# A change to a kernel

A Trainium2 kernel in Tile for eight cores. Each change is traced through the code before it is run; then its result is given, and at the end why.

## The inputs

From the reference program:

~~~python
D_MODEL = 1024
BATCH = 1
SEQ = 1024
DEPTH = 1
MEM_LEN = 256
HG_HEADS = 4
HG_DK = 128
HG_DV = 128
HG_WIDTH = HG_HEADS * HG_DV
HG_CHUNK = 64
SG_GROUPS = 4
SG_DIM = 128
SG_WIDTH = SG_GROUPS * SG_DIM
SG_CHUNK = 128
MIX_WIDTH = HG_WIDTH + SG_WIDTH
IN_WIDTH = 4 * HG_WIDTH + 2 * SG_WIDTH
X_HEADS = 4
X_HEAD_DIM = D_MODEL // X_HEADS
D_FF = 2816
ALPHA = (2.0 * DEPTH) ** 0.25
BETA = (8.0 * DEPTH) ** -0.25
LN_EPS = 1e-5
kernel_name = "hybrid_hgrn2_sgu_macaron_deepnorm"
_drawn_inputs = setup_float32
def setup_float32(seed: int = 0) -> dict:
    key = jax.random.key(0)
    ks = iter(jax.random.split(key, 48))
    L = DEPTH
    def nrm(shape, scale):
        return jax.random.normal(next(ks), shape, jnp.float32) * scale
    def gain(shape):
        return 1.0 + nrm(shape, 0.05)
    def bias(shape):
        return nrm(shape, 0.01)
    d_in = D_MODEL ** -0.5
    f_in = D_FF ** -0.5
    return {
        "x": nrm((BATCH, SEQ, D_MODEL), 1.0),
        "mem": nrm((BATCH, MEM_LEN, D_MODEL), 1.0),
        "ffn1_w_gate": nrm((L, D_MODEL, D_FF), d_in),
        "ffn1_w_up": nrm((L, D_MODEL, D_FF), d_in),
        "ffn1_w_down": nrm((L, D_FF, D_MODEL), f_in * BETA),
        "ln1_g": gain((L, D_MODEL)),
        "ln1_b": bias((L, D_MODEL)),
        "w_in": nrm((L, D_MODEL, IN_WIDTH), d_in),
        "hg_lb_logits": nrm((DEPTH + 1, HG_HEADS, HG_DK), 0.5),
        "hg_norm_g": gain((L, HG_DV)),
        "sg_ln_g": gain((L, SG_GROUPS, SG_DIM)),
        "sg_ln_b": bias((L, SG_GROUPS, SG_DIM)),
        "sg_w_s": nrm((L, SG_GROUPS, SG_CHUNK, SG_CHUNK), SG_CHUNK ** -0.5),
        "sg_b_s": gain((L, SG_GROUPS, SG_CHUNK)),
        "w_out": nrm((L, MIX_WIDTH, D_MODEL), (MIX_WIDTH ** -0.5) * BETA),
        "ln2_g": gain((L, D_MODEL)),
        "ln2_b": bias((L, D_MODEL)),
        "mem_ln_g": gain((L, D_MODEL)),
        "mem_ln_b": bias((L, D_MODEL)),
        "xa_w_q": nrm((L, D_MODEL, D_MODEL), d_in),
        "xa_w_k": nrm((L, D_MODEL, D_MODEL), d_in),
        "xa_w_v": nrm((L, D_MODEL, D_MODEL), d_in * BETA),
        "xa_w_o": nrm((L, D_MODEL, D_MODEL), d_in * BETA),
        "ln3_g": gain((L, D_MODEL)),
        "ln3_b": bias((L, D_MODEL)),
        "ffn2_w_gate": nrm((L, D_MODEL, D_FF), d_in),
        "ffn2_w_up": nrm((L, D_MODEL, D_FF), d_in),
        "ffn2_w_down": nrm((L, D_FF, D_MODEL), f_in * BETA),
        "ln4_g": gain((L, D_MODEL)),
        "ln4_b": bias((L, D_MODEL)),
    }
def setup_float32(seed=0):
    import zlib
    import numpy as np
    out = dict(_drawn_inputs(seed))
    spreads = {}
    factors = {'ln1_b': 4.805,
     'hg_norm_g': 5.016,
     'sg_ln_g': 7.085,
     'sg_ln_b': 30.206,
     'sg_b_s': 5.238,
     'ln2_b': 5.637,
     'mem_ln_g': 8.0,
     'mem_ln_b': 41.0,
     'ln3_b': 5.657,
     'ln4_b': 5.86}
    for name, (base, spread) in spreads.items():
        noise = np.random.default_rng([zlib.crc32(name.encode()), seed]).standard_normal(out[name].shape)
        drawn = base * np.exp(spread * noise) if base else spread * noise
        out[name] = __import__('jax').numpy.asarray(drawn.astype(out[name].dtype))
    for name, factor in factors.items():
        out[name] = (out[name] * factor).astype(out[name].dtype)
    return out
def setup_inputs():
    return {k: jnp.asarray(v).astype(jnp.bfloat16) for k, v in setup_float32(0).items()}
~~~

## The kernel

This version passes the check below. Parts that the changes do not touch are left out, as marked.

~~~python
import numpy as np
from concourse import bass, mybir
from concourse.libnrt import PhysicalAddress, get_dma_mask_from_physical, logical_to_physical_core_id
F32 = mybir.dt.float32
BF16 = mybir.dt.bfloat16
U16 = mybir.dt.uint16
AF = mybir.ActivationFunctionType
OP = mybir.AluOpType
AX = mybir.AxisListType
P = 128
KB = 8
KORD = (4, 5, 6, 0, 7, 1, 2, 3)
D = 1024
ALPHA = 2.0 ** 0.25
EPS = 1e-5
EPS_R = EPS / (ALPHA * ALPHA)
BIG = 1e34
def input_shard_spec():
    tok2 = ("core_a", "core_b")
    all8 = ("core_a", "core_b", "hbm")
    return {
        "x": (None, tok2, None),
# ... lines 23 to 31 left out
def kernel(tc, ins, outs):
    nc = tc.nc
    V, A, T, G, S = nc.vector, nc.scalar, nc.tensor, nc.gpsimd, nc.sync
    out = outs[0]
    before = np.zeros((8 * P, 8), np.float32)
# ... lines 37 to 40 left out
    with ExitStack() as st:
        cst = st.enter_context(tc.tile_pool(name="cst", bufs=1))
        wp = st.enter_context(tc.tile_pool(name="wp", bufs=10))
        act = st.enter_context(tc.tile_pool(name="act", bufs=1))
        rot = st.enter_context(tc.tile_pool(name="rot", bufs=2))
        pmm = st.enter_context(tc.tile_pool(name="pmm", bufs=4, space=bass.MemoryType.PSUM))
        py = st.enter_context(tc.tile_pool(name="py", bufs=1, space=bass.MemoryType.PSUM))
        ptr = st.enter_context(tc.tile_pool(name="ptr", bufs=2, space=bass.MemoryType.PSUM))
        def mm_bank(shape, dt=F32):
            return pmm.tile(shape, dt, tag="mm", name="mm")
        def tr_bank(shape):
            return ptr.tile(shape, BF16, tag="tr", name="tr")
        def ybank():
            return [py.tile([P, 512], F32, tag=f"y{h}", name=f"y{h}") for h in range(2)]
        COLS = ((0, 512), (512, 896), (896, 1024))
        def ypieces(y, z):
            return [y[0][:], y[1][:, 0:384], z[:, 0:P]]
        fz = cst.tile([P, 512], BF16, name="fz")
        V.memset(fz[:], 0.0)
        def fill(n):
            ps = mm_bank([P, 512])
            for i in range(n):
                m = T.matmul(ps[:], lhsT=fz[:, 0:P], rhs=fz[:], start=True, stop=True)
                if i == 0:
                    tc.keep_in_program_order(m)
        part_mine = act.tile([P, D], BF16, name="part_mine")
        part_recv = act.tile([P, D], BF16, name="part_recv")
        kv_mine = act.tile([P, 512], BF16, name="kv_mine")
        kv_all = act.tile([P, 8, 512], BF16, name="kv_all")
        be_mine = act.tile([P, 4], F32, name="be_mine")
        be_all = act.tile([P, 8, 4], F32, name="be_all")
        st_mine = act.tile([P, 512], BF16, name="st_mine")
        st_all = act.tile([P, 8, 512], BF16, name="st_all")
        o_mine = act.tile([P, D], BF16, name="o_mine")
        o_all = act.tile([P, 7, D], BF16, name="o_all")
        cc = st.enter_context(tc.collective(
            replica_groups=[list(range(8))],
            shared_outs=[part_recv[:], kv_all[:], be_all[:], st_all[:], o_all[:]], sems=14))
        s_part, s_kv, s_be, s_st, s_h3, s_part2, *s_o = cc.sems
        region = [None]
        def order(*engines):
            if region[0] is not None:
                region[0].__exit__(None, None, None)
            region[0] = tc.manual_schedule(engines=set(engines)) if engines else None
            if engines:
                region[0].__enter__()
        PE, ACT, DVE, POOL = (mybir.EngineType.PE, mybir.EngineType.Activation, mybir.EngineType.DVE,
                              mybir.EngineType.Pool)
        order(PE)
        xin = [act.tile([P, D], BF16, tag="tmp", bufs=8, name="xin") for _ in range(2)]
# ... lines 91 to 94 left out
        issued, depth = [], 3
        def load(out, in_):
            d = S.dma_start(out=out, in_=in_)
            if len(issued) >= depth:
                tc.add_manual_dep(d.ins, issued[-depth].ins.name, mybir.DependencyInfo(
                    mybir.DependencyClass.Sync, mybir.DependencyReason.DATA), reason="pace")
            issued.append(d)
        def wtile():
            return wp.tile([P, 4096], BF16, tag="w", name="w")
        wg, wu, wd = ins["ffn1_w_gate"], ins["ffn1_w_up"], ins["ffn1_w_down"]
        f1_gu = []
        for p in range(6):
# ... lines 107 to 109 left out
            for j, w in enumerate((wg, wu)):
                for k0, k1 in (((0, 4), (4, 8)) if p == 0 else ((0, 8),)):
                    load(out=tv[:, j, k0:k1, 0:n],
                         in_=w[0, k0 * P:k1 * P, p * 256:p * 256 + n].rearrange("(k p) n -> p k n", p=P))
            f1_gu.append(tv)
            if p == 2:
                memt = act.tile([P, 2, D], BF16, tag="m6", name="memt")
                load(out=memt[:], in_=ins["mem"][0].rearrange("(b p) d -> p b d", p=P))
        def load_rows(w, r0, nb):
            t = wtile()
            tv = t[:].rearrange("p (b n) -> p b n", b=4)
            for b0 in range(0, nb, 2):
                b1 = min(b0 + 2, nb)
                load(out=tv[:, b0:b1, :],
                     in_=w[r0 + b0 * P:r0 + b1 * P, :].rearrange("(b p) n -> p b n", p=P))
            return tv
        def load_cols(w, c0, n):
            t = wtile()
            tv = t[:].rearrange("p (k n) -> p k n", k=KB)
            for k0 in (0, 4):
                load(out=tv[:, k0:k0 + 4, 0:n],
                     in_=w[k0 * P:(k0 + 4) * P, c0:c0 + n].rearrange("(k p) n -> p k n", p=P))
            return tv
# ... lines 133 to 137 left out
        sgw = act.tile([P, 4, P], BF16, name="sgw")
# ... lines 139 to 143 left out
        w_v = load_cols(w_in, 2560, 512)
        w_u = load_cols(w_in, 2048, 512)
        w_g = load_cols(w_in, 1536, 512)
        w_o = [load_rows(ins["w_out"][0], b * 512, 4) for b in range(2)]
        depth = 2
        w_xq = [load_cols(ins["xa_w_q"][0], b * 512, 512) for b in range(2)]
        depth = 3
        w_xo = [load_rows(ins["xa_w_o"][0], b * 512, 4) for b in range(2)]
        f2 = []
# ... lines 153 to 157 left out
        ident = cst.tile([P, P], BF16, name="ident")
        G.memset(ident[:], 0.0)
        G.affine_select(out=ident[:], in_=ident[:], compare_op=OP.not_equal, fill=1.0, base=0,
                        pattern=[[-1, P]], channel_multiplier=1)
        tri = cst.tile([P, P], BF16, name="tri")
        G.memset(tri[:], 1.0)
        G.affine_select(out=tri[:], in_=tri[:], compare_op=OP.is_ge, fill=0.0, base=0,
                        pattern=[[1, P]], channel_multiplier=-1)
        ones = cst.tile([P, P], BF16, name="ones")
        G.memset(ones[:], 1.0)
        epsr = cst.tile([P, 2], F32, name="epsr")
        G.memset(epsr[:], EPS_R)
        mhalf = cst.tile([P, 4], F32, name="mhalf")
        G.memset(mhalf[:], -0.5)
        segm = cst.tile([P, 4, P], F32, name="segm")
        G.memset(segm[:], 1.0)
        G.memset(segm[:, :, 0:1], 0.0)
        rows = cst.tile([P, P], BF16, name="rows")
        G.memset(rows[:], 0.0)
# ... lines 177 to 193 left out
        bsb = act.tile([P, 4, P], BF16, name="bsb")
        G.dma_start(out=bsb[:].rearrange("p g c -> p (g c)"),
                    in_=ins["sg_b_s"][0].rearrange("g c -> (g c)").unsqueeze(0).to_broadcast([P, 512]))
        ln4r = cst.tile([1, 2, D], BF16, name="ln4r")
        G.dma_start(out=ln4r[:, 0, :], in_=ins["ln4_g"][0:1, :])
        G.dma_start(out=ln4r[:, 1, :], in_=ins["ln4_b"][0:1, :])
        ln4 = cst.tile([P, 2, D], BF16, name="ln4")
        pid_g = G.partition_id()
        bef = cst.tile([P, 8], F32, name="bef")
        G.dma_start(out=bef[:], in_=before_t[bass.ds(pid_g * P, P), :])
        xT = act.tile([P, KB, 256], BF16, tag="x4", name="xT")
# ... lines 205 to 207 left out
        for b in range(2):
            for hf in range(2):
# ... lines 210 to 214 left out
                else:
                    A.copy(out=xT[:, 4:8, bass.ds(off_a[1 - b] * P, P)], in_=tp[:])
            fill(2)
        def ln_stats(y, eps):
            stt = rot.tile([P, 3, 6], F32, tag="bst", name="bst")
            for i, t in enumerate(y):
                V.bn_stats(out=stt[:, i, :], in_=t)
            mv = rot.tile([P, 2], F32, tag="mv", name="mv")
            V.bn_aggr(out=mv[:], in_=stt[:, 0:len(y), :].rearrange("p a b -> p (a b)"))
            rs = rot.tile([P, 2], F32, tag="rs", name="rs")
            V.tensor_scalar(out=mv[:, 1:2], in0=mv[:, 1:2], scalar1=eps, scalar2=None, op0=OP.add)
            G.tensor_tensor(out=rs[:, 0:1], in0=mv[:, 1:2], in1=mhalf[:, 0:1], op=OP.pow)
            G.tensor_scalar(out=rs[:, 1:2], in0=mv[:, 0:1], scalar1=rs[:, 0:1], scalar2=-1.0,
                            op0=OP.mult, op1=OP.mult)
            return mv, rs
        def ln_norm(y, mv, rs):
            n = rot.tile([P, D], BF16, tag="nrm", bufs=3, name="nrm")
            c = 512
            for t in y[1:]:
                w = t.shape[-1]
                V.tensor_scalar(out=n[:, c:c + w], in0=t, scalar1=mv[:, 0:1], scalar2=rs[:, 0:1],
                                op0=OP.subtract, op1=OP.mult)
                c += w
            A.activation(out=n[:, 0:512], in_=y[0], func=AF.Identity, scale=rs[:, 0:1], bias=rs[:, 1:2])
            return n
        def ln_out(n, gn, bn, dst, c0=0, dve=True):
            for hf in (1, 0):
                tp = tr_bank([P, 4, P])
                for k in range(4):
                    kk = hf * 4 + k
                    T.transpose(tp[:, k, :], n[:, kk * P:(kk + 1) * P], ident[:])
                for k in range(4):
                    kk = hf * 4 + k
                    if hf == 0 or not dve:
                        A.activation(out=dst[:, kk, c0:c0 + P], in_=tp[:, k, :], func=AF.Identity,
                                     scale=pc(gn, kk), bias=pc(bn, kk))
                    else:
                        V.tensor_scalar(out=dst[:, kk, c0:c0 + P], in0=tp[:, k, :], scalar1=pc(gn, kk),
                                        scalar2=pc(bn, kk), op0=OP.mult, op1=OP.add)
        def ln_T(y, eps, gn, bn, dst, which):
            n = ln_norm(y, *ln_stats(y, eps))
            fill(5)
            bc = []
            for hf in range(2):
                ps = mm_bank([P, 512])
                m = T.matmul(ps[:], lhsT=ones[0:1, :], rhs=ln4r[:, which, hf * 512:hf * 512 + 512], start=True, stop=True)
                tc.keep_in_program_order(m)
                bc.append(ps)
            fill(2)
            ln_out(n, gn, bn, dst)
            for hf in range(2):
                A.copy(out=ln4[:, which, hf * 512:hf * 512 + 512], in_=bc[hf][:])
        hT = act.tile([P, 11, 256], BF16, tag="h7", name="hT")
        h1T = act.tile([P, KB, P], BF16, tag="hres", bufs=2, name="h1T")
        mT = act.tile([P, KB, 256], BF16, name="mT")
        mem_n = []
        for p in range(6):
            if p == 3:
                order(PE, ACT, DVE)
                prm = cst.tile([P, P], F32, name="prm")
                tp = tr_bank([P, 4, P])
                T.transpose(tp[:, 0, :], rows[:], ident[:])
                V.tensor_copy(out=prm[:], in_=tp[:, 0, :])
                def pc(nm, i):
                    return prm[:, col[nm] + i:col[nm] + i + 1]
            if p in (3, 4):
                my = [memt[:, p - 3, 0:512], memt[:, p - 3, 512:1024]]
                mem_n.append(ln_norm(my, *ln_stats(my, EPS)))
            if p > 3:
                ln_out(mem_n[p - 4], "mem_ln_g", "mem_ln_b", mT, (p - 4) * P)
            nb = 2 if p < 5 else 1
            gp = mm_bank([P, 2, 256])
            up = mm_bank([P, 2, 256])
            for dst, j in ((gp, 0), (up, 1)):
                for b in range(nb):
# ... lines 290 to 292 left out
            sg = rot.tile([P, 2, 256], F32, tag="sg", name="sg")
# ... lines 294 to 296 left out
        kt = act.tile([P, 4, 4, P], BF16, tag="m6", name="kt")
        sc = act.tile([P, 4, P], BF16, name="sc")
        G.memset(kt[:], 0.0)
        G.memset(sc[:], 0.0)
        lb = cst.tile([P, 3, 4], F32, name="lb")
        lo = col["hg_lb_logits"]
        V.tensor_tensor(out=lb[:, 1, :], in0=prm[:, lo + 4:lo + 8], in1=prm[:, lo:lo + 4], op=OP.subtract)
        A.activation(out=lb[:, 2, :], in_=lb[:, 1, :], func=AF.Exp)
        V.tensor_scalar(out=lb[:, 2, :], in0=lb[:, 2, :], scalar1=1.0, scalar2=None, op0=OP.add)
        V.reciprocal(out=lb[:, 0, :], in_=lb[:, 2, :])
        V.tensor_scalar(out=lb[:, 1, :], in0=lb[:, 0, :], scalar1=-1.0, scalar2=1.0, op0=OP.mult, op1=OP.add)
        V.tensor_scalar(out=lb[:, 2, :], in0=lb[:, 1, :], scalar1=-1.0, scalar2=None, op0=OP.mult)
        sgl = act.tile([P, 4], F32, name="sgl")
        V.tensor_scalar(out=sgl[:], in0=prm[:, col["sg_ln_g"]:col["sg_ln_g"] + 4], scalar1=1.0 / ALPHA, scalar2=None,
                        op0=OP.mult)
        def ffn1_down(dst, hf, c0, first, last):
            for b in range(11):
                T.matmul(dst[:], lhsT=hT[:, b, c0:c0 + P], rhs=f1_d[b // 4][:, b % 4, hf * 512:hf * 512 + 512],
                         start=(first and b == 0), stop=(last and b == 10), skip_group_check=True)
        for hf in range(2):
# ... lines 317 to 320 left out
            else:
                V.tensor_copy(out=part_mine[:, 512:1024], in_=yp[:])
        def to_partner(dst, src, sem):
            for arm in tc.SwitchCoreId([POOL], n=128):
                me = arm.pa.phys
                pa = PhysicalAddress.from_phys(me ^ 1)
                cc.remote_dma(dst, src, remote_sem=sem, pid=pa.pnc, routing_id=pa.rid,
                              dma_engine_mask=get_dma_mask_from_physical(me, me ^ 1))
            cc.wait_inc(sem, 16, acquire=[dst])
        to_partner(part_recv[:], part_mine[:], s_part)
        def residual(dst, c0, c1, src, t0):
            for kk in range(c0 // P, c1 // P):
                T.matmul(dst[:, kk * P - c0:(kk + 1) * P - c0], lhsT=src[:, kk, t0:t0 + P], rhs=ident[:],
                         start=(kk == c0 // P), stop=False, skip_group_check=True)
        def own(dst, c0, c1):
            for b in range(11):
                T.matmul(dst, lhsT=hT[:, b, P:2 * P], rhs=f1_d[b // 4][:, b % 4, c0:c1],
                         start=False, stop=False, skip_group_check=True)
        def add_part(dst, c0, c1):
            T.matmul(dst, lhsT=ident[:], rhs=part_recv[:, c0:c1], start=False, stop=True, skip_group_check=True)
# ... lines 341 to 350 left out
        n1 = ln_norm(y, *ln_stats(y, EPS_R))
        kvp = mm_bank([P, 512])
        for k in range(KB):
            T.matmul(kvp[:, 0:256], lhsT=wkvv[:, 0, k, :], rhs=mT[:, k, :], start=(k == 0), stop=(k == KB - 1))
        for mb in range(2):
            for k in range(KB):
                T.matmul(kvp[:, 256 + mb * P:256 + (mb + 1) * P], lhsT=mT[:, k, mb * P:(mb + 1) * P],
                         rhs=wkvv[:, 1, k, :], start=(k == 0), stop=(k == KB - 1))
        wT = act.tile([P, 4, P], BF16, name="wT")
        tp = tr_bank([P, 4, P])
        for g in range(4):
            T.transpose(tp[:, g, :], sgw[:, g, :], ident[:])
        V.tensor_tensor(out=wT[:], in0=tp[:], in1=tri[:].unsqueeze(1).to_broadcast([P, 4, P]), op=OP.mult)
        fill(3)
        ln_out(n1, "ln1_g", "ln1_b", h1T)
        A.copy(out=kv_mine[:], in_=kvp[:])
        inc = cc.remote_dma_broadcast_einops(kv_all[:], kv_mine[:], remote_sem=s_kv, repeat="R p f -> S p R f")
        cc.wait_inc(s_kv, inc, acquire=[kv_all[:]])
        def proj_T_h(ps, w, src, heads):
            for h in heads:
                for k in KORD:
                    T.matmul(ps[:, h, :], lhsT=w[:, k, h * P:(h + 1) * P], rhs=src[:, k, :],
                             start=(k == KORD[0]), stop=(k == KORD[-1]))
        def proj_T(w, src):
            ps = mm_bank([P, 4, P])
            proj_T_h(ps, w, src, range(4))
            return ps
# ... lines 378 to 390 left out
        def out_part(dst, c0, c1, w, src, kks, last):
            for kk in kks:
                T.matmul(dst, lhsT=src[:, kk, :], rhs=w[kk // 4][:, kk % 4, c0:c1],
                         start=False, stop=(last and kk == kks[-1]), skip_group_check=True)
        def proj_tok(w, src):
            ps = mm_bank([P, 512])
            for k in range(KB):
                T.matmul(ps[:], lhsT=src[:, k, :], rhs=w[:, k, :], start=(k == 0), stop=(k == KB - 1))
            return ps
        order(PE, ACT, DVE, POOL)
        sig = act.tile([P, 4, P], F32, tag="tmp", bufs=8, name="sig")
        lf = act.tile([P, 4, P], F32, tag="tmp", bufs=8, name="lf")
        kk_ = act.tile([P, 4, P], F32, name="kk_")
        bcs = act.tile([P, 4, P], F32, name="bcs")
        iv = act.tile([P, 512], BF16, name="iv")
        dke = act.tile([P, 4, P], F32, tag="tmp", bufs=8, name="dke")
        kdT = act.tile([P, 4, P], BF16, name="kdT")
        bm_ = act.tile([P, 4, 4, 32], F32, tag="tmp", bufs=8, name="bm_")
        es = [act.tile([P, 4, P], F32, tag="ke", bufs=4, name="ke") for _ in range(4)]
        eb = act.tile([P, 4, P], F32, tag="tmp", bufs=8, name="eb")
        qh = act.tile([P, 4, P], BF16, name="qh")
        qt = act.tile([P, 4, P], BF16, name="qt")
        kd = act.tile([P, 4, P], BF16, name="kd")
        vg = act.tile([P, 4, P], F32, tag="tmp", bufs=8, name="vg")
        uT = act.tile([P, 4, P], F32, tag="tmp", bufs=8, name="uT")
# ... lines 416 to 420 left out
        sgb = act.tile([P, 4, P], F32, name="sgb")
        for g in range(4):
            V.scalar_tensor_tensor(out=sgb[:, g, :], in0=rp[:, g, :], scalar=pc("sg_ln_b", g), in1=bsb[:, g, :],
                                   op0=OP.mult, op1=OP.add)
        ivp = proj_tok(w_iv, h1T)
        qp = proj_T(w_q, h1T)
        vp = proj_tok(w_v, h1T)
        A.activation(out=sig[:], in_=fp[:], func=AF.Tanh, scale=0.5)
        V.tensor_scalar(out=sig[:], in0=sig[:], scalar1=0.5, scalar2=0.5, op0=OP.mult, op1=OP.add)
        for hh in range(2):
            hs = slice(2 * hh, 2 * hh + 2)
# ... lines 432 to 443 left out
        V.tensor_copy(out=be_mine[:], in_=bcs[:, :, P - 1])
        inc = cc.remote_dma_broadcast_einops(be_all[:], be_mine[:], remote_sem=s_be, repeat="R p f -> S p R f")
        cc.wait_inc(s_be, inc, acquire=[be_all[:]])
        b4 = bcs[:].rearrange("p h (i t) -> p h i t", t=32)
        mid = bcs[:, :, 15:P:32]
        def ke_sub(E, i):
            n = 32 * (i + 1)
            E.tensor_tensor(out=es[i][:, :, 0:n], in0=bcs[:, :, 0:n], in1=mid[:, :, i:i + 1].to_broadcast([P, 4, n]),
                            op=OP.subtract)
        def ke_exp(i):
            n = 32 * (i + 1)
            A.activation(out=es[i][:, :, 0:n], in_=es[i][:, :, 0:n], func=AF.Exp, scale=-1.0)
        def ke_mul(i):
            n = 32 * (i + 1)
            V.scalar_tensor_tensor(out=kt[:, i, :, 0:n], in0=es[i][:, :, 0:n], scalar=BIG, in1=kk_[:, :, 0:n],
                                   op0=OP.min, op1=OP.mult)
        ke_sub(V, 3)
        ke_sub(V, 2)
        G.tensor_tensor(out=bm_[:], in0=b4, in1=mid.unsqueeze(3).to_broadcast([P, 4, 4, 32]), op=OP.subtract)
        ke_sub(G, 1)
        ke_sub(G, 0)
        for hh in range(2):
            hs = slice(2 * hh, 2 * hh + 2)
            for h in (2 * hh, 2 * hh + 1):
                A.activation(out=dke[:, h, :], in_=bcs[:, h, :], func=AF.Exp, scale=-1.0, bias=bcs[:, h, P - 1:P])
            V.tensor_tensor(out=kdT[:, hs, :], in0=dke[:, hs, :], in1=kk_[:, hs, :], op=OP.mult)
        tp = tr_bank([P, 4, P])
        for h in range(4):
            T.transpose(tp[:, h, :], kdT[:, h, :], ident[:])
        A.activation(out=bm_[:], in_=bm_[:], func=AF.Exp)
        A.activation(out=eb[:], in_=bcs[:], func=AF.Exp)
        A.copy(out=iv[:], in_=ivp[:])
        ke_exp(3)
# ... lines 477 to 479 left out
        V.scalar_tensor_tensor(out=qt[:], in0=bm_[:].rearrange("p h i t -> p h (i t)"), scalar=BIG, in1=qp[:],
                               op0=OP.min, op1=OP.mult)
        V.tensor_copy(out=kd[:], in_=tp[:])
        V.tensor_tensor(out=qh[:], in0=eb[:], in1=qp[:], op=OP.mult)
# ... lines 484 to 487 left out
        uu = mm_bank([P, 4, P])
        proj_T_h(uu, w_u, h1T, (0, 1))
        upp = mm_bank([P, 4, P])
        for h in range(4):
            T.matmul(upp[:, h, :], lhsT=kd[:, h, :], rhs=iv[:, h * P:(h + 1) * P], start=True, stop=True)
        A.copy(out=st_mine[:], in_=upp[:].rearrange("p h d -> p (h d)"))
        A.activation(out=vg[:], in_=vp[:].rearrange("p (g c) -> p g c", g=4), func=AF.Gelu_apprx_tanh)
        inc = cc.remote_dma_broadcast_einops(st_all[:], st_mine[:], remote_sem=s_st, repeat="R p f -> S p R f")
        cc.wait_inc(s_st, inc, acquire=[st_all[:]])
        proj_T_h(uu, w_u, h1T, (2, 3))
        A.activation(out=uT[:], in_=uu[:], func=AF.Gelu_apprx_tanh)
        gp = proj_tok(w_g, h1T)
        scp = mm_bank([P, 4, P])
        for h in range(4):
            for i in range(4):
                T.matmul(scp[:, h, 32 * i:32 * i + 32], lhsT=kt[:, i, h, :], rhs=qt[:, h, 32 * i:32 * i + 32],
                         start=True, stop=True)
        bmk = act.tile([P, 8, 4], F32, name="bmk")
        sfx = act.tile([P, 8, 4], F32, name="sfx")
        G.tensor_tensor(out=bmk[:], in0=be_all[:], in1=bef[:].unsqueeze(2).to_broadcast([P, 8, 4]), op=OP.mult)
        G.tensor_copy(out=sfx[:, 6, :], in_=bmk[:, 7, :])
        for c in range(5, -1, -1):
            G.tensor_tensor(out=sfx[:, c, :], in0=sfx[:, c + 1, :], in1=bmk[:, c + 1, :], op=OP.add)
        vst = act.tile([P, 4, 6], F32, name="vst")
        vmv = act.tile([P, 4, 2], F32, name="vmv")
# ... lines 513 to 516 left out
        vrs = act.tile([P, 4], F32, name="vrs")
        V.tensor_scalar(out=vrs[:], in0=vmv[:, :, 1], scalar1=EPS, scalar2=None, op0=OP.add)
        G.tensor_tensor(out=vrs[:], in0=vrs[:], in1=mhalf[:], op=OP.pow)
        V.copy_predicated(out=sc[:], mask=tri[:].bitcast(U16).unsqueeze(1).to_broadcast([P, 4, P]), data=scp[:])
        ub = act.tile([P, 4, P], F32, tag="tmp", bufs=8, name="ub")
        G.tensor_tensor(out=ub[:], in0=uT[:], in1=sgb[:], op=OP.mult)
        ug = act.tile([P, 4, P], F32, tag="tmp", bufs=8, name="ug")
        for g in range(4):
            A.activation(out=ug[:, g, :], in_=uT[:, g, :], func=AF.Copy, scale=sgl[:, g:g + 1])
        vn = act.tile([P, 4, P], BF16, name="vn")
# ... lines 527 to 529 left out
        gt = act.tile([P, 512], F32, tag="tmp", bufs=8, name="gt")
        A.activation(out=gt[:], in_=gp[:], func=AF.Tanh, scale=0.5)
        wgt = act.tile([P, 8, 4], F32, name="wgt")
        A.activation(out=wgt[:, 0:7, :], in_=sfx[:, 0:7, :], func=AF.Exp)
        V.tensor_tensor(out=wgt[:, 0:7, :], in0=wgt[:, 0:7, :], in1=bef[:, 0:7].unsqueeze(2).to_broadcast([P, 7, 4]),
                        op=OP.mult)
        sp = mm_bank([P, 4, P])
        for g in range(4):
            T.matmul(sp[:, g, :], lhsT=vn[:, g, :], rhs=wT[:, g, :], start=True, stop=True)
# ... lines 539 to 542 left out
        mixT = act.tile([P, 8, P], BF16, name="mixT")
        V.tensor_tensor(out=ug[:], in0=sp[:], in1=ug[:], op=OP.mult)
        V.scalar_tensor_tensor(out=mixT[:, 4:8, :], in0=ub[:], scalar=1.0 / ALPHA, in1=ug[:], op0=OP.mult, op1=OP.add)
        us = act.tile([P, 7, 4, P], BF16, tag="h7", name="us")
        gs_ = act.tile([P, 4, P], F32, tag="tmp", bufs=8, name="gs_")
        n_us = 0
        for pr_ in range(2):
            for c in range(7):
                for h in (2 * pr_, 2 * pr_ + 1):
                    src = st_all[:, c, h * P:(h + 1) * P]
                    e = "AVGAVAVGAVAVAVVGAVAVAGVAVAVA"[n_us]
                    n_us += 1
                    if e == "G":
                        G.tensor_scalar(out=us[:, c, h, :], in0=src, scalar1=wgt[:, c, h:h + 1], scalar2=None,
                                        op0=OP.mult)
                    elif e == "A":
                        A.activation(out=us[:, c, h, :], in_=src, func=AF.Copy, scale=wgt[:, c, h:h + 1])
                    else:
                        V.tensor_scalar(out=us[:, c, h, :], in0=src, scalar1=wgt[:, c, h:h + 1], scalar2=None,
                                        op0=OP.mult)
        V.scalar_tensor_tensor(out=gs_[:].rearrange("p h d -> p (h d)"), in0=gt[:], scalar=1.0, in1=gp[:],
                               op0=OP.add, op1=OP.mult)
        sq = act.tile([P, 4, P], F32, tag="tmp", bufs=8, name="sq")
        ss = act.tile([P, 4], F32, name="ss")
        rr = act.tile([P, 4], F32, name="rr")
        og = act.tile([P, 4, P], F32, tag="tmp", bufs=8, name="og")
        oa = act.tile([P, 4, P], BF16, name="oa")
        for pr_ in range(2):
# ... lines 571 to 577 left out
            V.tensor_tensor(out=og[:, hs, :], in0=ops[pr_][:], in1=gs_[:, hs, :], op=OP.mult)
            V.tensor_scalar(out=rr[:, hs], in0=ss[:, hs], scalar1=1.0 / P, scalar2=EPS, op0=OP.mult, op1=OP.add)
            G.tensor_tensor(out=rr[:, hs], in0=rr[:, hs], in1=mhalf[:, hs], op=OP.pow)
        for i in range(2):
            out_part(yb[i][:, 0:COLS[i][1] - COLS[i][0]], *COLS[i], w_o, mixT, (4, 5, 6, 7), False)
        for pr_ in range(2):
            hs = slice(2 * pr_, 2 * pr_ + 2)
            for h in (2 * pr_, 2 * pr_ + 1):
# ... lines 586 to 591 left out
        def out_last(yb, w, src, kks, done):
            z = mm_bank([P, 512])
            y = ypieces(yb, z)
            for i in range(2):
                out_part(y[i], *COLS[i], w, src, kks, True)
            residual(y[2], *COLS[2], done, 0)
            out_part(y[2], *COLS[2], w, src, range(KB), True)
            return y
        y = out_last(yb, w_o, mixT, (0, 1, 2, 3), h1T)
        h2T = act.tile([P, KB, P], BF16, tag="hres", bufs=2, name="h2T")
        ln_T(y, EPS_R, "ln2_g", "ln2_b", h2T, 0)
        order(PE, ACT, DVE)
        qT = act.tile([P, 8, P], BF16, tag="tmp", bufs=8, name="qT")
        mx = act.tile([P, 4], F32, name="mx")
        sm = act.tile([P, 4], F32, name="sm")
        pr = act.tile([P, 4, 256], BF16, tag="tmp", bufs=8, name="pr")
        pn = act.tile([P, 4, 256], BF16, tag="tmp", bufs=8, name="pn")
        pT = act.tile([P, 4, 2, P], BF16, tag="tmp", bufs=8, name="pT")
        oT = act.tile([P, 8, P], BF16, tag="tmp", bufs=8, name="oT")
        def q_head(h):
            ps = mm_bank([P, 2, P])
            for e in range(2):
                j = 2 * (h % 2) + e
                for k in KORD:
                    T.matmul(ps[:, e, :], lhsT=w_xq[h // 2][:, k, j * P:(j + 1) * P], rhs=h2T[:, k, :],
                             start=(k == KORD[0]), stop=(k == KORD[-1]))
            A.activation(out=qT[:, 2 * h:2 * h + 2, :], in_=ps[:], func=AF.Copy, scale=1.0 / 16)
        def score(h):
            ps = mm_bank([P, 256])
            for e in range(2):
                T.matmul(ps[:], lhsT=qT[:, 2 * h + e, :], rhs=kv_all[:, 2 * h + e, 0:256], start=(e == 0), stop=(e == 1))
            V.tensor_reduce(out=mx[:, h:h + 1], in_=ps[:], axis=AX.X, op=OP.max, negate=True)
            return ps
        def soft(h, ps):
            A.activation(out=pr[:, h, :], in_=ps[:], func=AF.Exp, bias=mx[:, h:h + 1], accum_out=sm[:, h:h + 1])
        def norm(h):
            V.reciprocal(out=sm[:, h:h + 1], in_=sm[:, h:h + 1])
            V.tensor_scalar(out=pn[:, h, :], in0=pr[:, h, :], scalar1=sm[:, h:h + 1], scalar2=1.0 / ALPHA,
                            op0=OP.mult, op1=OP.mult)
        def p_trans(h):
            tp = tr_bank([P, 2, P])
            for mb in range(2):
                T.transpose(tp[:, mb, :], pn[:, h, mb * P:(mb + 1) * P], ident[:])
            V.tensor_copy(out=pT[:, h], in_=tp[:])
        def pv(h):
            ps = mm_bank([P, 2, P])
            for e in range(2):
                for mb in range(2):
                    T.matmul(ps[:, e, :], lhsT=kv_all[:, 2 * h + e, 256 + mb * P:256 + (mb + 1) * P],
                             rhs=pT[:, h, mb, :], start=(mb == 0), stop=(mb == 1))
            A.copy(out=oT[:, 2 * h:2 * h + 2, :], in_=ps[:])
# ... lines 643 to 672 left out
        h3T = act.tile([P, KB, P], BF16, tag="hres", bufs=2, name="h3T")
# ... lines 674 to 677 left out
        h2f = act.tile([P, 11, 256], BF16, tag="h7", name="h2f")
        def gate_up(i, src, c0):
# ... lines 680 to 690 left out
            sg = rot.tile([P, 4, P], F32, tag="sg", name="sg")
# ... lines 692 to 695 left out
        def down(dst, c0, c1, t0, first):
            for b in range(11):
                T.matmul(dst, lhsT=h2f[:, b, t0:t0 + P], rhs=f2_d[b // 4][:, b % 4, c0:c1],
                         start=(first and b == 0), stop=(first and b == 10), skip_group_check=True)
# ... lines 700 to 711 left out
        A.activation(out=epsr[:, 1:2], in_=epsr[:, 0:1], func=AF.Sqrt)
# ... lines 713 to 720 left out
        stt = rot.tile([P, 3, 6], F32, tag="bst", name="bst")
        for i in range(3):
            V.bn_stats(out=stt[:, i, :], in_=y[i])
        mv = rot.tile([P, 2], F32, tag="mv", name="mv")
        V.bn_aggr(out=mv[:], in_=stt[:].rearrange("p a b -> p (a b)"))
        rs = rot.tile([P, 2], F32, tag="rs", name="rs")
        A.activation(out=rs[:, 0:1], in_=mv[:, 1:2], func=AF.Sqrt, bias=epsr[:, 0:1])
        of = act.tile([P, D], F32, tag="x4", name="of")
        def centre(c0, c1):
            for i, (p0, p1) in enumerate(COLS):
                a, b = max(c0, p0), min(c1, p1)
                if a < b:
                    V.scalar_tensor_tensor(out=of[:, a:b], in0=y[i][:, a - p0:b - p0], scalar=mv[:, 0:1],
                                           in1=ln4[:, 0, a:b], op0=OP.subtract, op1=OP.mult)
        def scale(c0, c1):
            V.scalar_tensor_tensor(out=o_mine[:, c0:c1], in0=of[:, c0:c1], scalar=rs[:, 1:2], in1=ln4[:, 1, c0:c1],
                                   op0=OP.mult, op1=OP.add)
        centre(0, 256)
        V.reciprocal(out=rs[:, 1:2], in_=rs[:, 0:1])
# ... lines 740 to 747 left out
        for arm in tc.SwitchCoreId([POOL], n=512):
            me, rank = arm.pa.phys, arm.logical % 8
            def phys(r):
                return logical_to_physical_core_id(arm.logical - rank + r, arm.node_id_4)
            if rank == 0:
                for hf in range(4):
                    for gi, (a, b) in enumerate(groups):
                        total = sum(bin(get_dma_mask_from_physical(phys(r), me)).count("1") for r in range(a, b))
                        cc.wait_inc(s_o[2 * hf + gi], total, acquire=[o_all[:, a - 1:b - 1, pieces[hf]]])
            else:
                pa = PhysicalAddress.from_phys(phys(0))
# ... lines 759 to 772 left out
~~~

## The check

Each version is built for the chip and then run in the instruction-level simulator with its race detector on. The run must end, and the outputs must be finite and agree with the reference within bounds. A version can fail by a data race, a semaphore race, a deadlock, NaN or inf, wrong values, a read of memory that it has not written, or a refusal by the build. The simulator fills memory that was never written with NaN and refuses most reads of bytes that still belong to an earlier tile. Tile gives a tile its slot at its first write; tiles of one tag take their slots in the order in which the code first writes them, while other ready work may be reordered; a deadlock over slots is found when the kernel is built. The race detector takes semaphore waits and drains, with what follows from them, as order. Queue order serves between TensorE's matmuls and transposes, except in the row-tile case below; on another engine it does not order a compute instruction's write after an earlier compute instruction's read, whatever the distance. It also counts as data races, when nothing orders them, two engines on one PSUM bank and 32-partition quadrant, reads included; two matmuls from different row tiles of one tiling mode into one bank and quadrant; and two Pool instructions in which different Q7 cores both read or both write the same 16 partitions, the cores being counted from each operand's start partition. A wait on an engine's compute instruction covers its earlier compute instructions. Most reads of SBUF or PSUM bytes last written under another tensor's name are refused, padding included.

## Change 1, to the kernel above

~~~diff
--- before.py
+++ after.py
@@ -69,14 +69,14 @@
         kv_all = act.tile([P, 8, 512], BF16, name="kv_all")
         be_mine = act.tile([P, 4], F32, name="be_mine")
         be_all = act.tile([P, 8, 4], F32, name="be_all")
-        st_mine = act.tile([P, 512], BF16, name="st_mine")
-        st_all = act.tile([P, 8, 512], BF16, name="st_all")
+        st_mine = act.tile([P, 2, 256], BF16, name="st_mine")
+        st_all = [act.tile([P, 8, 256], BF16, name=f"st_all{i}") for i in range(2)]
         o_mine = act.tile([P, D], BF16, name="o_mine")
         o_all = act.tile([P, 7, D], BF16, name="o_all")
         cc = st.enter_context(tc.collective(
             replica_groups=[list(range(8))],
-            shared_outs=[part_recv[:], kv_all[:], be_all[:], st_all[:], o_all[:]], sems=14))
-        s_part, s_kv, s_be, s_st, s_h3, s_part2, *s_o = cc.sems
+            shared_outs=[part_recv[:], kv_all[:], be_all[:], st_all[0][:], st_all[1][:], o_all[:]], sems=15))
+        s_part, s_kv, s_be, s_st0, s_st1, s_h3, s_part2, *s_o = cc.sems
         region = [None]
         def order(*engines):
             if region[0] is not None:
@@ -112,7 +112,7 @@
                     load(out=tv[:, j, k0:k1, 0:n],
                          in_=w[0, k0 * P:k1 * P, p * 256:p * 256 + n].rearrange("(k p) n -> p k n", p=P))
             f1_gu.append(tv)
-            if p == 2:
+            if p == 1:
                 memt = act.tile([P, 2, D], BF16, tag="m6", name="memt")
                 load(out=memt[:], in_=ins["mem"][0].rearrange("(b p) d -> p b d", p=P))
         def load_rows(w, r0, nb):
@@ -141,11 +141,11 @@
         w_f = load_cols(w_in, 512, 512)
         w_iv = load_cols(w_in, 1024, 512)
         w_q = load_cols(w_in, 0, 512)
+        depth = 2
         w_v = load_cols(w_in, 2560, 512)
         w_u = load_cols(w_in, 2048, 512)
         w_g = load_cols(w_in, 1536, 512)
         w_o = [load_rows(ins["w_out"][0], b * 512, 4) for b in range(2)]
-        depth = 2
         w_xq = [load_cols(ins["xa_w_q"][0], b * 512, 512) for b in range(2)]
         depth = 3
         w_xo = [load_rows(ins["xa_w_o"][0], b * 512, 4) for b in range(2)]
@@ -169,7 +169,10 @@
         G.memset(epsr[:], EPS_R)
         mhalf = cst.tile([P, 4], F32, name="mhalf")
         G.memset(mhalf[:], -0.5)
-        segm = cst.tile([P, 4, P], F32, name="segm")
+        segc = cst.tile([P, 4, 8], F32, name="segc")
+        G.memset(segc[:], 1.0)
+        G.memset(segc[:, :, 0:1], 0.0)
+        segm = cst.tile([P, 4, P], BF16, name="segm")
         G.memset(segm[:], 1.0)
         G.memset(segm[:, :, 0:1], 0.0)
         rows = cst.tile([P, P], BF16, name="rows")
@@ -215,7 +218,7 @@
                 else:
                     A.copy(out=xT[:, 4:8, bass.ds(off_a[1 - b] * P, P)], in_=tp[:])
             fill(2)
-        def ln_stats(y, eps):
+        def ln_stats(y, eps, between=None):
             stt = rot.tile([P, 3, 6], F32, tag="bst", name="bst")
             for i, t in enumerate(y):
                 V.bn_stats(out=stt[:, i, :], in_=t)
@@ -224,7 +227,9 @@
             rs = rot.tile([P, 2], F32, tag="rs", name="rs")
             V.tensor_scalar(out=mv[:, 1:2], in0=mv[:, 1:2], scalar1=eps, scalar2=None, op0=OP.add)
             G.tensor_tensor(out=rs[:, 0:1], in0=mv[:, 1:2], in1=mhalf[:, 0:1], op=OP.pow)
-            G.tensor_scalar(out=rs[:, 1:2], in0=mv[:, 0:1], scalar1=rs[:, 0:1], scalar2=-1.0,
+            if between is not None:
+                between()
+            V.tensor_scalar(out=rs[:, 1:2], in0=mv[:, 0:1], scalar1=rs[:, 0:1], scalar2=-1.0,
                             op0=OP.mult, op1=OP.mult)
             return mv, rs
         def ln_norm(y, mv, rs):
@@ -253,14 +258,13 @@
                                         scalar2=pc(bn, kk), op0=OP.mult, op1=OP.add)
         def ln_T(y, eps, gn, bn, dst, which):
             n = ln_norm(y, *ln_stats(y, eps))
-            fill(5)
+            fill(6)
             bc = []
             for hf in range(2):
                 ps = mm_bank([P, 512])
                 m = T.matmul(ps[:], lhsT=ones[0:1, :], rhs=ln4r[:, which, hf * 512:hf * 512 + 512], start=True, stop=True)
                 tc.keep_in_program_order(m)
                 bc.append(ps)
-            fill(2)
             ln_out(n, gn, bn, dst)
             for hf in range(2):
                 A.copy(out=ln4[:, which, hf * 512:hf * 512 + 512], in_=bc[hf][:])
@@ -269,7 +273,7 @@
         mT = act.tile([P, KB, 256], BF16, name="mT")
         mem_n = []
         for p in range(6):
-            if p == 3:
+            if p == 2:
                 order(PE, ACT, DVE)
                 prm = cst.tile([P, P], F32, name="prm")
                 tp = tr_bank([P, 4, P])
@@ -277,11 +281,11 @@
                 V.tensor_copy(out=prm[:], in_=tp[:, 0, :])
                 def pc(nm, i):
                     return prm[:, col[nm] + i:col[nm] + i + 1]
+            if p in (2, 3):
+                my = [memt[:, p - 2, 0:512], memt[:, p - 2, 512:1024]]
+                mem_n.append(ln_norm(my, *ln_stats(my, EPS)))
             if p in (3, 4):
-                my = [memt[:, p - 3, 0:512], memt[:, p - 3, 512:1024]]
-                mem_n.append(ln_norm(my, *ln_stats(my, EPS)))
-            if p > 3:
-                ln_out(mem_n[p - 4], "mem_ln_g", "mem_ln_b", mT, (p - 4) * P)
+                ln_out(mem_n[p - 3], "mem_ln_g", "mem_ln_b", mT, (p - 3) * P)
             nb = 2 if p < 5 else 1
             gp = mm_bank([P, 2, 256])
             up = mm_bank([P, 2, 256])
@@ -348,7 +352,13 @@
         add_part(y[1], *COLS[1])
         own(y[2], *COLS[2])
         add_part(y[2], *COLS[2])
-        n1 = ln_norm(y, *ln_stats(y, EPS_R))
+        wT = act.tile([P, 4, P], BF16, name="wT")
+        tp = tr_bank([P, 4, P])
+        for g in range(4):
+            T.transpose(tp[:, g, :], sgw[:, g, :], ident[:])
+        mv1, rs1 = ln_stats(y, EPS_R, lambda: V.tensor_tensor(
+            out=wT[:], in0=tp[:], in1=tri[:].unsqueeze(1).to_broadcast([P, 4, P]), op=OP.mult))
+        n1 = ln_norm(y, mv1, rs1)
         kvp = mm_bank([P, 512])
         for k in range(KB):
             T.matmul(kvp[:, 0:256], lhsT=wkvv[:, 0, k, :], rhs=mT[:, k, :], start=(k == 0), stop=(k == KB - 1))
@@ -356,16 +366,8 @@
             for k in range(KB):
                 T.matmul(kvp[:, 256 + mb * P:256 + (mb + 1) * P], lhsT=mT[:, k, mb * P:(mb + 1) * P],
                          rhs=wkvv[:, 1, k, :], start=(k == 0), stop=(k == KB - 1))
-        wT = act.tile([P, 4, P], BF16, name="wT")
-        tp = tr_bank([P, 4, P])
-        for g in range(4):
-            T.transpose(tp[:, g, :], sgw[:, g, :], ident[:])
-        V.tensor_tensor(out=wT[:], in0=tp[:], in1=tri[:].unsqueeze(1).to_broadcast([P, 4, P]), op=OP.mult)
-        fill(3)
         ln_out(n1, "ln1_g", "ln1_b", h1T)
         A.copy(out=kv_mine[:], in_=kvp[:])
-        inc = cc.remote_dma_broadcast_einops(kv_all[:], kv_mine[:], remote_sem=s_kv, repeat="R p f -> S p R f")
-        cc.wait_inc(s_kv, inc, acquire=[kv_all[:]])
         def proj_T_h(ps, w, src, heads):
             for h in heads:
                 for k in KORD:
@@ -424,7 +426,6 @@
                                    op0=OP.mult, op1=OP.add)
         ivp = proj_tok(w_iv, h1T)
         qp = proj_T(w_q, h1T)
-        vp = proj_tok(w_v, h1T)
         A.activation(out=sig[:], in_=fp[:], func=AF.Tanh, scale=0.5)
         V.tensor_scalar(out=sig[:], in0=sig[:], scalar1=0.5, scalar2=0.5, op0=OP.mult, op1=OP.add)
         for hh in range(2):
@@ -467,33 +468,52 @@
             for h in (2 * hh, 2 * hh + 1):
                 A.activation(out=dke[:, h, :], in_=bcs[:, h, :], func=AF.Exp, scale=-1.0, bias=bcs[:, h, P - 1:P])
             V.tensor_tensor(out=kdT[:, hs, :], in0=dke[:, hs, :], in1=kk_[:, hs, :], op=OP.mult)
-        tp = tr_bank([P, 4, P])
+        vp = mm_bank([P, 512])
+        for k0 in (0, 4):
+            hs = slice(k0 // 2, k0 // 2 + 2)
+            for k in range(k0, k0 + 4):
+                T.matmul(vp[:], lhsT=h1T[:, k, :], rhs=w_v[:, k, :], start=(k == 0), stop=(k == KB - 1))
+            tp = tr_bank([P, 2, P])
+            for h in (k0 // 2, k0 // 2 + 1):
+                T.transpose(tp[:, h % 2, :], kdT[:, h, :], ident[:])
+            V.tensor_copy(out=kd[:, hs, :], in_=tp[:])
+        uu = mm_bank([P, 4, P])
+        proj_T_h(uu, w_u, h1T, (0,))
+        upp = mm_bank([P, 4, P])
         for h in range(4):
-            T.transpose(tp[:, h, :], kdT[:, h, :], ident[:])
+            T.matmul(upp[:, h, :], lhsT=kd[:, h, :], rhs=iv[:, h * P:(h + 1) * P], start=True, stop=True)
+        A.copy(out=iv[:], in_=ivp[:])
         A.activation(out=bm_[:], in_=bm_[:], func=AF.Exp)
         A.activation(out=eb[:], in_=bcs[:], func=AF.Exp)
-        A.copy(out=iv[:], in_=ivp[:])
+        for i, sem in enumerate((s_st0, s_st1)):
+            A.copy(out=st_mine[:, i, :], in_=upp[:, 2 * i:2 * i + 2, :].rearrange("p h d -> p (h d)"))
+            inc = cc.remote_dma_broadcast_einops(st_all[i][:], st_mine[:, i, :], remote_sem=sem, repeat="R p f -> S p R f")
+            cc.wait_inc(sem, inc, acquire=[st_all[i][:]])
+        inc = cc.remote_dma_broadcast_einops(kv_all[:], kv_mine[:], remote_sem=s_kv, repeat="R p f -> S p R f")
+        cc.wait_inc(s_kv, inc, acquire=[kv_all[:]])
         ke_exp(3)
         ke_exp(2)
         ke_exp(1)
         ke_exp(0)
         V.scalar_tensor_tensor(out=qt[:], in0=bm_[:].rearrange("p h i t -> p h (i t)"), scalar=BIG, in1=qp[:],
                                op0=OP.min, op1=OP.mult)
-        V.tensor_copy(out=kd[:], in_=tp[:])
         V.tensor_tensor(out=qh[:], in0=eb[:], in1=qp[:], op=OP.mult)
         ke_mul(3)
         ke_mul(2)
         ke_mul(1)
         ke_mul(0)
-        uu = mm_bank([P, 4, P])
-        proj_T_h(uu, w_u, h1T, (0, 1))
-        upp = mm_bank([P, 4, P])
-        for h in range(4):
-            T.matmul(upp[:, h, :], lhsT=kd[:, h, :], rhs=iv[:, h * P:(h + 1) * P], start=True, stop=True)
-        A.copy(out=st_mine[:], in_=upp[:].rearrange("p h d -> p (h d)"))
+        bmk = act.tile([P, 4, 8], F32, name="bmk")
+        pre = act.tile([P, 4, 8], F32, name="pre")
+        wgt = act.tile([P, 4, 8], F32, name="wgt")
+        V.tensor_tensor(out=bmk[:], in0=be_all[:].rearrange("p c h -> p h c"),
+                        in1=bef[:].unsqueeze(1).to_broadcast([P, 4, 8]), op=OP.mult)
+        V.tensor_tensor_scan(out=pre[:].rearrange("p h c -> p (h c)"), data0=segc[:].rearrange("p h c -> p (h c)"),
+                             data1=bmk[:].rearrange("p h c -> p (h c)"), initial=0.0, op0=OP.mult, op1=OP.add)
+        V.tensor_tensor(out=pre[:], in0=pre[:, :, 7:8].to_broadcast([P, 4, 8]), in1=pre[:], op=OP.subtract)
+        A.activation(out=wgt[:], in_=pre[:], func=AF.Exp)
+        V.tensor_tensor(out=wgt[:], in0=wgt[:], in1=bef[:].unsqueeze(1).to_broadcast([P, 4, 8]), op=OP.mult)
         A.activation(out=vg[:], in_=vp[:].rearrange("p (g c) -> p g c", g=4), func=AF.Gelu_apprx_tanh)
-        inc = cc.remote_dma_broadcast_einops(st_all[:], st_mine[:], remote_sem=s_st, repeat="R p f -> S p R f")
-        cc.wait_inc(s_st, inc, acquire=[st_all[:]])
+        proj_T_h(uu, w_u, h1T, (1, 2, 3))
         proj_T_h(uu, w_u, h1T, (2, 3))
         A.activation(out=uT[:], in_=uu[:], func=AF.Gelu_apprx_tanh)
         gp = proj_tok(w_g, h1T)
@@ -502,12 +522,6 @@
             for i in range(4):
                 T.matmul(scp[:, h, 32 * i:32 * i + 32], lhsT=kt[:, i, h, :], rhs=qt[:, h, 32 * i:32 * i + 32],
                          start=True, stop=True)
-        bmk = act.tile([P, 8, 4], F32, name="bmk")
-        sfx = act.tile([P, 8, 4], F32, name="sfx")
-        G.tensor_tensor(out=bmk[:], in0=be_all[:], in1=bef[:].unsqueeze(2).to_broadcast([P, 8, 4]), op=OP.mult)
-        G.tensor_copy(out=sfx[:, 6, :], in_=bmk[:, 7, :])
-        for c in range(5, -1, -1):
-            G.tensor_tensor(out=sfx[:, c, :], in0=sfx[:, c + 1, :], in1=bmk[:, c + 1, :], op=OP.add)
         vst = act.tile([P, 4, 6], F32, name="vst")
         vmv = act.tile([P, 4, 2], F32, name="vmv")
         for g in range(4):
@@ -529,10 +543,6 @@
                             op0=OP.subtract, op1=OP.mult)
         gt = act.tile([P, 512], F32, tag="tmp", bufs=8, name="gt")
         A.activation(out=gt[:], in_=gp[:], func=AF.Tanh, scale=0.5)
-        wgt = act.tile([P, 8, 4], F32, name="wgt")
-        A.activation(out=wgt[:, 0:7, :], in_=sfx[:, 0:7, :], func=AF.Exp)
-        V.tensor_tensor(out=wgt[:, 0:7, :], in0=wgt[:, 0:7, :], in1=bef[:, 0:7].unsqueeze(2).to_broadcast([P, 7, 4]),
-                        op=OP.mult)
         sp = mm_bank([P, 4, P])
         for g in range(4):
             T.matmul(sp[:, g, :], lhsT=vn[:, g, :], rhs=wT[:, g, :], start=True, stop=True)
@@ -549,16 +559,16 @@
         for pr_ in range(2):
             for c in range(7):
                 for h in (2 * pr_, 2 * pr_ + 1):
-                    src = st_all[:, c, h * P:(h + 1) * P]
+                    src = st_all[pr_][:, c, (h % 2) * P:(h % 2 + 1) * P]
                     e = "AVGAVAVGAVAVAVVGAVAVAGVAVAVA"[n_us]
                     n_us += 1
                     if e == "G":
-                        G.tensor_scalar(out=us[:, c, h, :], in0=src, scalar1=wgt[:, c, h:h + 1], scalar2=None,
+                        G.tensor_scalar(out=us[:, c, h, :], in0=src, scalar1=wgt[:, h, c:c + 1], scalar2=None,
                                         op0=OP.mult)
                     elif e == "A":
-                        A.activation(out=us[:, c, h, :], in_=src, func=AF.Copy, scale=wgt[:, c, h:h + 1])
+                        A.activation(out=us[:, c, h, :], in_=src, func=AF.Copy, scale=wgt[:, h, c:c + 1])
                     else:
-                        V.tensor_scalar(out=us[:, c, h, :], in0=src, scalar1=wgt[:, c, h:h + 1], scalar2=None,
+                        V.tensor_scalar(out=us[:, c, h, :], in0=src, scalar1=wgt[:, h, c:c + 1], scalar2=None,
                                         op0=OP.mult)
         V.scalar_tensor_tensor(out=gs_[:].rearrange("p h d -> p (h d)"), in0=gt[:], scalar=1.0, in1=gp[:],
                                op0=OP.add, op1=OP.mult)
@@ -578,6 +588,7 @@
             V.tensor_tensor(out=og[:, hs, :], in0=ops[pr_][:], in1=gs_[:, hs, :], op=OP.mult)
             V.tensor_scalar(out=rr[:, hs], in0=ss[:, hs], scalar1=1.0 / P, scalar2=EPS, op0=OP.mult, op1=OP.add)
             G.tensor_tensor(out=rr[:, hs], in0=rr[:, hs], in1=mhalf[:, hs], op=OP.pow)
+        A.activation(out=epsr[:, 1:2], in_=epsr[:, 0:1], func=AF.Exp)
         for i in range(2):
             out_part(yb[i][:, 0:COLS[i][1] - COLS[i][0]], *COLS[i], w_o, mixT, (4, 5, 6, 7), False)
         for pr_ in range(2):
~~~

### Trace

1. The diff, hunk by hunk.
 - `st_mine` becomes [P, 2, 256]; `st_all` becomes two [P, 8, 256] tiles; `sems=15`, with `s_st0` and `s_st1`.
 - `memt` is loaded at p == 1; `depth = 2` starts before `w_v`.
 - New `segc` [P, 4, 8] F32; `segm` becomes BF16.
 - `ln_stats` gains `between`; `rs[:, 1:2]` moves from Pool to Vector.
 - `fill(6)` replaces `fill(5)` and a later `fill(2)`.
 - The memory norms start at p = 2, their transposes at p = 3.
 - `wT` and its tag-"tr" bank move ahead of `n1`.
 - The `kv_all` broadcast moves later.
 - `vp`, `tp`, `kd`, `uu`, `upp` and the copy to `iv` are reordered (tags "mm" and "tr").
 - `bmk`, `pre`, `wgt` are rebuilt as [P, 4, 8] with a scan.
 - `us` reads `st_all[pr_]` and `wgt[:, h, c:c + 1]`.
 - An Exp into `epsr[:, 1:2]` is added.

2. Semaphores. Named are part, kv, be, st0, st1, h3, part2: seven. 15 - 7 = 8 remain for `s_o`, where 14 - 6 = 8 stood before. The index `2 * hf + gi` reaches 7 at hf = 3, gi = 1. The count fits.

3. State shapes. Loop i = 0 copies `upp[:, 0:2, :]`, 256 columns, into `st_mine[:, 0, :]`; i = 1 copies heads 2 and 3. The reader at pr_ = 1, h = 3 takes `st_all[1][:, c, 128:256]`, which is head 3. For h = 0 it takes `st_all[0][:, c, 0:128]`. Each tile has its own semaphore and its own `acquire`. The indexing agrees.

4. Weights. `segc` is 0 at c = 0 of each head and 1 elsewhere, so the scan gives `pre[c]` = bmk0 + ... + bmk_c, restarting at each head. Total minus prefix is bmk_{c+1} + ... + bmk7. At c = 6 that is bmk7, the old `sfx[:, 6, :]`; at c = 0 it is bmk1 + ... + bmk7, also as before. Is the in-place subtract safe when `in0` is column 7 of the same tile? Within a head column 7 is the last element written, and its own read precedes that write. The operands are F32 in SBUF, and the Trainium skill's VectorE page gives `tensor_tensor` no two-port mode, so no second half is written early. The values agree.

5. Early memory norm. `memt` is requested after the p = 1 weights and read at p = 2. `prm` is written from `rows` before `pc` is used at p = 3. `mem_n[p - 3]` at p = 3 is the tile appended at p = 2; at p = 4 it is the one from p = 3. "nrm" has three buffers and at most two are live. The tile dependencies order the load before the read.

6. `between`. The lambda is called inside `ln_stats`, while `tp` still names the `sgw` transposes. Its Vector multiply reads one PSUM input and one SBUF input, which is legal. The new Vector `tensor_scalar` for `rs` has SBUF operands, and Tile places the cross-engine wait after the Pool power. `segm`'s use is left out; 0 and 1 are exact in BF16.

7. The reordered block; first question: who writes `iv` before its read? The lines in order are
 `T.matmul(upp[:, h, :], lhsT=kd[:, h, :], rhs=iv[:, h * P:(h + 1) * P], start=True, stop=True)`
 and, after that loop, `A.copy(out=iv[:], in_=ivp[:])`.
 The only printed write of `iv` now follows all four reads. Before the change the copy came ahead of the matmuls. `iv` is an untagged tile of "act" with one slot, so no earlier tile supplies its bytes. Lines 432 to 443 are left out and the change does not touch them; the printed copy from `ivp` writes the whole tile and is the one the earlier order relied on. In code order, `iv` has no contents when `upp` reads it, and the copy becomes a write after a read: it must come after the four matmuls.

8. Second question: can `upp` get a bank? "mm" has `bufs=4`. Walking the tag from `ivp`:
 - `ivp` is written by `proj_tok`; its one printed reader is `A.copy(out=iv[:], in_=ivp[:])`.
 - `qp` is held until `qt` and `qh` have read it.
 - `vp` is held until `vg` has read it.
 - `uu` is written by head 0 and held until `uT` has read it.
 - `upp` is the fifth.
 `ivp`, `qp`, `vp` and `uu` fill all four slots. `upp`'s first write therefore needs one of those four to be released.

9. Each possible release, under `order(PE, ACT, DVE, POOL)`, which keeps those engines in program order:
 - `ivp`: needs the copy to `iv`, which by step 7 follows the `upp` matmuls.
 - `qp`: `qt` needs `bm_` after its Exp on ACT, which stands behind the copy to `iv` on that engine.
 - `vp`: `vg` is on ACT, behind the copy and behind the `st_mine` copies that read `upp` itself.
 - `uu`: `uT` needs heads 1 to 3, whose matmuls stand behind `upp` on TensorE.
 Every route leads back to `upp`. The cycle is: `upp` matmul waits for the slot of `ivp`; its release waits for the copy to `iv`; the copy waits for the `upp` matmul that reads `iv`.

10. Does the old order show the same cycle? There `ivp`, `qp`, `vp` and `uu` were also live, but the copy to `iv` stood before the matmuls with nothing to wait for from `upp`. It released `ivp`, and `upp` took that slot. The moved copy is what closes the loop.

11. Could the missing contents of `iv` break the cycle? `iv` gets its slot at its first write, which is that same copy. If the matmul has to have an address for `iv`, it waits for the copy; if the copy must follow the matmul as a later write, it waits for the matmul. If both held, that would be a second stall at the same spot. Only if the early read left no dependency at all would the copy go first. Were a slot available and the read issued anyway, it would be a read of memory never written.

12. Remaining places, briefly. The call for heads (1, 2, 3) is followed by the old (2, 3): heads 2 and 3 are computed twice with `start=True`, giving the same values since their groups are complete. The two-head `tp` banks are released by the `kd` copies, with two "tr" slots. The `vp` groups interleave with transposes in another bank. `h % 2` for h = 2, 3 gives 0, 1, matching `kd[:, 2:4, :]`. The Exp into `epsr[:, 1:2]` is overwritten later by the Sqrt. gate_up, input_shard_spec and proj_arriving are partly left out and decide nothing here.

13. Weighing. The one fault is the copy to `iv` placed after its readers. It has two faces: a read ahead of any write, which would show in simulation, and a slot cycle on "mm", found while the kernel is built. Scheduling precedes simulation, and the four-bank count holds on every schedule. The forecast is a deadlock found by the build; a refused read of unwritten memory is the nearest alternative.

Verdict before the run: it deadlocks (chance of passing: 4 in 100).

### Result

The version deadlocked.

~~~text
concourse.bass_interp.DeadlockException: Deadlock detected!
Tile mm_1046 (needed by I-1047, InstMatmult from kernel.py::484) is waiting for a slot of tag 'mm' (without tag= or offset=, a tile's tag is its name) of pool 'pmm' (bufs=4); all of that tag's slots are held by mm_1020, mm_1037, mm_950, mm_959.
Tile w_220 (needed by I-221, InstDMACopy from kernel.py::97) is waiting for a slot of tag 'w' (without tag= or offset=, a tile's tag is its name) of pool 'wp' (bufs=10); all of that tag's slots are held by w_190, w_193, w_196, w_199, w_202, w_205, w_208, w_211, w_214, w_217.
If the tiles on a line above must be live at the same time, raise bufs= for their tag or give some of them another tag.
Core 0, ins I-224, InstDMACopy from kernel.py::97 deadlocked waiting for instruction I-221, InstDMACopy from kernel.py::97 to start in instruction I-224
Core 0, ins I-225, InstDMACopy from kernel.py::97 deadlocked waiting for instruction I-221, InstDMACopy from kernel.py::97 to complete in instruction I-225
Core 0, ins I-233, InstDMACopy from kernel.py::97 deadlocked waiting for instruction I-230, InstDMACopy from kernels/tile_own_c3
~~~

## Trying a fix

Step 9 found this cycle. I-1047, line 484, is the first `upp` matmul and mm_1046 is `upp`; by matmul counts mm_950 is `ivp`, mm_959 `qp`, mm_1020 `vp`, mm_1037 `uu`. The w_220 wait is likely downstream. `iv` must be written before `upp` reads it.

~~~diff
--- before.py
+++ after.py
@@ -481,7 +481,7 @@
         proj_T_h(uu, w_u, h1T, (0,))
         upp = mm_bank([P, 4, P])
+        A.copy(out=iv[:], in_=ivp[:])
         for h in range(4):
             T.matmul(upp[:, h, :], lhsT=kd[:, h, :], rhs=iv[:, h * P:(h + 1) * P], start=True, stop=True)
-        A.copy(out=iv[:], in_=ivp[:])
         A.activation(out=bm_[:], in_=bm_[:], func=AF.Exp)
         A.activation(out=eb[:], in_=bcs[:], func=AF.Exp)
~~~

The copy now waits only for `ivp`, frees its bank for `upp`, and fills `iv` before the four matmuls. ACT keeps the same sequence, and no tile or byte is added. Afterwards `gp` can take the bank of `qp`, and `scp` that of `upp`. The remaining risk is a fault hidden behind the build: the BF16 `segm`, the scan weights or the split broadcasts. The repeated heads 2 and 3 only rewrite equal values. Chance of passing: 85 in 100.

The patched version passed the check.

The run confirms that the build finds slots for every tile and the check passes; it was not run on a chip. The patch cures the fault and gives up no workable overlap; the copy would also serve ahead of `vp = mm_bank([P, 512])`. "The copy now waits only for `ivp`" is false: under `order(PE, ACT, DVE, POOL)` it also stands behind the `dke` Exps on ACT. The w_220 reading rests on left-out lines and stays likely.

## Why change 1 failed

The rule comes from the check's slot rule: a tile takes its slot at its first write, so with every slot of a tag held, some holder's last access must be able to run without the new tile. Before the change the copy to `iv` stood ahead of the `upp` matmuls. That order both filled `iv` before its read and freed the bank of `ivp` for `upp`.

On a chip. The build stops while the instructions are being ordered, so no program exists and nothing reaches a chip.

The trace in hindsight. The forecast of a deadlock in the build was right. Steps 8 and 9 decided it and hold: the message shows four live "mm" tiles with `upp` waiting for a slot.

Step 12 holds on the repeated projection: the second call recomputes heads 2 and 3 only, and the patched version keeps it and passes.

On step 11's doubt, the result is that the slot cycle is reported, not a read of unwritten `iv`. Whether that read would have been refused is not run. Step 7 took the left-out lines 432 to 443 to hold no other write of `iv`; the runs do not show this, but the cycle does not turn on it, since a copy placed after the matmuls waits for their reads either way. The early read of step 13 is absent from the patched version.

To carry over. When a change moves the evacuation of a PSUM bank past matmuls that read its result, check that the write still precedes the read, and count the tag's live tiles at the next first write: with all slots held, some holder's last access must be able to run without the new tile.
